# Mixer start-up: the small per-channel vectors are loaded as rows and turned on TensorE, with the constant waits and first-group order rearranged

A Trainium2 kernel in raw Bass, reviewed for correctness before it was run.

## The reference

~~~python
import jax, jax.numpy as jnp
from jax import lax
import numpy as np
D_MODEL = 1024
BATCH = 1
SEQ = 2048
DEPTH = 1
HEAD_DIM = 64
ATTN_WIDTH = D_MODEL // 2
N_HEADS = ATTN_WIDTH // HEAD_DIM
N_KV_HEADS = 2
KV_GROUP = N_HEADS // N_KV_HEADS
KV_WIDTH = N_KV_HEADS * HEAD_DIM
WINDOW = 128
ATTN_BLOCK = 128
ROPE_THETA = 10000.0
NEG_INF = -1e30
LRU_WIDTH = D_MODEL - ATTN_WIDTH
LRU_BLOCKS = 8
LRU_BLOCK_DIM = LRU_WIDTH // LRU_BLOCKS
CONV_WIDTH = 4
LRU_C = 8.0
MIX_WIDTH = ATTN_WIDTH + LRU_WIDTH
IN_WIDTH = ATTN_WIDTH + 2 * KV_WIDTH + 2 * LRU_WIDTH
N_EXPERTS = 64
TOP_K = 8
N_GROUPS = 8
TOPK_GROUPS = 4
D_EXPERT = D_MODEL // 4
ROUTED_SCALE = 2.5
MOE_BLOCK = 128
ALPHA = (2.0 * DEPTH) ** 0.25
BETA = (8.0 * DEPTH) ** -0.25
NORM_EPS = 1e-5
kernel_name = "hymba_swa_rglru_moe_deepnorm"
def _layernorm(z, g, b):
    z32 = z.astype(jnp.float32)
    mu = z32.mean(-1, keepdims=True)
    var = jnp.square(z32 - mu).mean(-1, keepdims=True)
    out = (z32 - mu) * lax.rsqrt(var + NORM_EPS) * g.astype(jnp.float32) + b.astype(jnp.float32)
    return out.astype(z.dtype)
def _rmsnorm(z, g):
    z32 = z.astype(jnp.float32)
    return z32 * lax.rsqrt(jnp.square(z32).mean(-1, keepdims=True) + NORM_EPS) * g.astype(jnp.float32)
def _rope_tables(seq):
    pos = jnp.arange(seq, dtype=jnp.float32)
    inv_freq = ROPE_THETA ** (-jnp.arange(0, HEAD_DIM, 2, dtype=jnp.float32) / HEAD_DIM)
    ang = pos[:, None] * inv_freq[None, :]
    return jnp.cos(ang), jnp.sin(ang)
def _rope(t, cos, sin):
    t32 = t.astype(jnp.float32)
    t1, t2 = jnp.split(t32, 2, axis=-1)
    c = cos[None, :, None, :]
    s = sin[None, :, None, :]
    return jnp.concatenate([t1 * c - t2 * s, t2 * c + t1 * s], axis=-1)
def _sliding_window_attention(q, k, v, sinks):
    bsz, seq = q.shape[0], q.shape[1]
    nb = seq // ATTN_BLOCK
    qb = q.reshape(bsz, nb, ATTN_BLOCK, N_KV_HEADS, KV_GROUP, HEAD_DIM)
    def band(t):
        tp = jnp.pad(t.astype(jnp.float32), ((0, 0), (ATTN_BLOCK, 0), (0, 0), (0, 0)))
        tp = tp.reshape(bsz, nb + 1, ATTN_BLOCK, N_KV_HEADS, HEAD_DIM)
        return jnp.concatenate([tp[:, :-1], tp[:, 1:]], axis=2)
    kb, vb = band(k), band(v)
    logits = jnp.einsum('bnqhgd,bnkhd->bnhgqk', qb, kb) * (HEAD_DIM ** -0.5)
    blk = jnp.arange(nb)[:, None]
    qpos = blk * ATTN_BLOCK + jnp.arange(ATTN_BLOCK)[None, :]
    kpos = (blk - 1) * ATTN_BLOCK + jnp.arange(2 * ATTN_BLOCK)[None, :]
    diff = qpos[:, :, None] - kpos[:, None, :]
    allowed = (diff >= 0) & (diff < WINDOW) & (kpos[:, None, :] >= 0)
    logits = jnp.where(allowed[None, :, None, None], logits, NEG_INF)
    sink = sinks.astype(jnp.float32).reshape(1, 1, N_KV_HEADS, KV_GROUP, 1, 1)
    m = jnp.maximum(logits.max(-1, keepdims=True), sink)
    p = jnp.exp(logits - m)
    denom = p.sum(-1, keepdims=True) + jnp.exp(sink - m)
    out = jnp.einsum('bnhgqk,bnkhd->bnqhgd', p / denom, vb)
    return out.reshape(bsz, seq, ATTN_WIDTH)
def _causal_depthwise_conv(xr, conv_w, conv_b):
    out = lax.conv_general_dilated(
        xr, conv_w[:, None, :], window_strides=(1,), padding=[(CONV_WIDTH - 1, 0)],
        dimension_numbers=('NWC', 'WIO', 'NWC'), feature_group_count=LRU_WIDTH)
    return out + conv_b
def _rg_lru(xr, w_rg, b_rg, w_ig, b_ig, lam):
    bsz, seq = xr.shape[0], xr.shape[1]
    xb = xr.reshape(bsz, seq, LRU_BLOCKS, LRU_BLOCK_DIM)
    r = jax.nn.sigmoid(jnp.einsum('bsni,nij->bsnj', xb, w_rg).reshape(bsz, seq, LRU_WIDTH) + b_rg)
    i = jax.nn.sigmoid(jnp.einsum('bsni,nij->bsnj', xb, w_ig).reshape(bsz, seq, LRU_WIDTH) + b_ig)
    log_a = -LRU_C * r * jax.nn.softplus(-lam)
    a = jnp.exp(log_a)
    inp = jnp.sqrt(-jnp.expm1(2.0 * log_a)) * (i * xr)
    def combine(left, right):
        a1, b1 = left
        a2, b2 = right
        return a1 * a2, a2 * b1 + b2
    _, h = lax.associative_scan(combine, (a, inp), axis=1)
    return h
def _hybrid_mixer(x, w_in, conv_w, conv_b, w_rg, b_rg, w_ig, b_ig, lam, sinks, g_attn, g_lru, w_out, cos, sin):
    bsz, seq, _ = x.shape
    f32 = jnp.float32
    u = x @ w_in
    q, k, v, xr, yg = jnp.split(
        u, [ATTN_WIDTH, ATTN_WIDTH + KV_WIDTH, ATTN_WIDTH + 2 * KV_WIDTH,
            ATTN_WIDTH + 2 * KV_WIDTH + LRU_WIDTH], axis=-1)
    q = _rope(q.reshape(bsz, seq, N_HEADS, HEAD_DIM), cos, sin)
    k = _rope(k.reshape(bsz, seq, N_KV_HEADS, HEAD_DIM), cos, sin)
    v = v.reshape(bsz, seq, N_KV_HEADS, HEAD_DIM)
    attn = _sliding_window_attention(q, k, v, sinks)
    xc = _causal_depthwise_conv(xr.astype(f32), conv_w.astype(f32), conv_b.astype(f32))
    hr = _rg_lru(xc, w_rg.astype(f32), b_rg.astype(f32), w_ig.astype(f32), b_ig.astype(f32), lam.astype(f32))
    lru = jax.nn.gelu(yg.astype(f32)) * hr
    mixed = jnp.concatenate([_rmsnorm(attn, g_attn), _rmsnorm(lru, g_lru)], axis=-1).astype(x.dtype)
    return mixed @ w_out
def _moe(h, w_router, e_bias, w_gate, w_up, w_down, ws_gate, ws_up, ws_down):
    bsz, seq, dm = h.shape
    f32 = jnp.float32
    n_tok = bsz * seq
    hf = h.reshape(n_tok, dm)
    scores = jax.nn.sigmoid(hf.astype(f32) @ w_router.astype(f32))
    sel = scores + e_bias.astype(f32)
    grp = sel.reshape(n_tok, N_GROUPS, N_EXPERTS // N_GROUPS)
    group_score = lax.top_k(grp, 2)[0].sum(-1)
    gidx = lax.top_k(group_score, TOPK_GROUPS)[1]
    gmask = jax.nn.one_hot(gidx, N_GROUPS, dtype=f32).sum(1) > 0
    emask = jnp.repeat(gmask, N_EXPERTS // N_GROUPS, axis=-1)
    _, idx = lax.top_k(jnp.where(emask, sel, -jnp.inf), TOP_K)
    wts = jnp.take_along_axis(scores, idx, axis=-1)
    wts = wts / wts.sum(-1, keepdims=True) * ROUTED_SCALE
    n_pairs = n_tok * TOP_K
    n_rows = (-(-n_pairs // MOE_BLOCK)) * MOE_BLOCK + N_EXPERTS * MOE_BLOCK
    n_blocks = n_rows // MOE_BLOCK
    flat_e = idx.reshape(-1).astype(jnp.int32)
    flat_tok = jnp.arange(n_pairs, dtype=jnp.int32) // TOP_K
    flat_w = wts.reshape(-1)
    order = jnp.argsort(flat_e, stable=True)
    sorted_e = flat_e[order]
    counts = jnp.bincount(flat_e, length=N_EXPERTS)
    padded = (counts + MOE_BLOCK - 1) // MOE_BLOCK * MOE_BLOCK
    pad_end = jnp.cumsum(padded)
    pad_start = pad_end - padded
    sort_start = jnp.cumsum(counts) - counts
    dest = pad_start[sorted_e] + (jnp.arange(n_pairs, dtype=jnp.int32) - sort_start[sorted_e])
    row_token = jnp.full((n_rows,), n_tok, jnp.int32).at[dest].set(flat_tok[order])
    row_weight = jnp.zeros((n_rows,), f32).at[dest].set(flat_w[order])
    block_expert = jnp.minimum(
        jnp.searchsorted(pad_end, jnp.arange(n_blocks) * MOE_BLOCK, side='right'), N_EXPERTS - 1)
    hp = jnp.concatenate([hf, jnp.zeros((1, dm), hf.dtype)], axis=0)
    def body(acc, blk):
        toks, bw, e = blk
        xb = hp[toks]
        yb = (jax.nn.silu(xb @ w_gate[e]) * (xb @ w_up[e])) @ w_down[e]
        return acc.at[toks].add(yb.astype(f32) * bw[:, None]), None
    acc0 = jnp.zeros((n_tok + 1, dm), f32)
    acc, _ = lax.scan(body, acc0, (row_token.reshape(n_blocks, MOE_BLOCK),
                                   row_weight.reshape(n_blocks, MOE_BLOCK), block_expert))
    shared = (jax.nn.silu(hf @ ws_gate) * (hf @ ws_up)) @ ws_down
    return (acc[:n_tok] + shared.astype(f32)).astype(h.dtype).reshape(bsz, seq, dm)
def setup_inputs(seed: int = 0) -> dict:
    key = jax.random.key(seed)
    ks = jax.random.split(key, 32)
    L = DEPTH
    f32 = jnp.float32
    def nrm(k, shape, scale):
        return jax.random.normal(k, shape, f32) * scale
    u = jax.random.uniform(ks[8], (L, LRU_WIDTH), f32, minval=0.9, maxval=0.999)
    s = u ** (1.0 / LRU_C)
    lam = jnp.log(s) - jnp.log1p(-s)
    return {
        "x": nrm(ks[0], (BATCH, SEQ, D_MODEL), 1.0),
        "w_in": nrm(ks[1], (L, D_MODEL, IN_WIDTH), D_MODEL ** -0.5),
        "conv_w": nrm(ks[2], (L, CONV_WIDTH, LRU_WIDTH), CONV_WIDTH ** -0.5),
        "conv_b": nrm(ks[3], (L, LRU_WIDTH), 0.02),
        "w_rg": nrm(ks[4], (L, LRU_BLOCKS, LRU_BLOCK_DIM, LRU_BLOCK_DIM), LRU_BLOCK_DIM ** -0.5),
        "b_rg": nrm(ks[5], (L, LRU_WIDTH), 0.02),
        "w_ig": nrm(ks[6], (L, LRU_BLOCKS, LRU_BLOCK_DIM, LRU_BLOCK_DIM), LRU_BLOCK_DIM ** -0.5),
        "b_ig": nrm(ks[7], (L, LRU_WIDTH), 0.02),
        "lam": lam,
        "sinks": nrm(ks[9], (L, N_HEADS), 0.5),
        "g_attn": 1.0 + nrm(ks[10], (L, ATTN_WIDTH), 0.02),
        "g_lru": 1.0 + nrm(ks[11], (L, LRU_WIDTH), 0.02),
        "w_out": nrm(ks[12], (L, MIX_WIDTH, D_MODEL), MIX_WIDTH ** -0.5 * BETA),
        "ln1_g": 1.0 + nrm(ks[13], (L, D_MODEL), 0.02),
        "ln1_b": nrm(ks[14], (L, D_MODEL), 0.02),
        "w_router": nrm(ks[15], (L, D_MODEL, N_EXPERTS), D_MODEL ** -0.5),
        "e_bias": nrm(ks[16], (L, N_EXPERTS), 0.01),
        "w_gate": nrm(ks[17], (L, N_EXPERTS, D_MODEL, D_EXPERT), D_MODEL ** -0.5),
        "w_up": nrm(ks[18], (L, N_EXPERTS, D_MODEL, D_EXPERT), D_MODEL ** -0.5),
        "w_down": nrm(ks[19], (L, N_EXPERTS, D_EXPERT, D_MODEL), D_EXPERT ** -0.5 * BETA),
        "ws_gate": nrm(ks[20], (L, D_MODEL, D_EXPERT), D_MODEL ** -0.5),
        "ws_up": nrm(ks[21], (L, D_MODEL, D_EXPERT), D_MODEL ** -0.5),
        "ws_down": nrm(ks[22], (L, D_EXPERT, D_MODEL), D_EXPERT ** -0.5 * BETA),
        "ln2_g": 1.0 + nrm(ks[23], (L, D_MODEL), 0.02),
        "ln2_b": nrm(ks[24], (L, D_MODEL), 0.02),
    }
def reference(x, w_in, conv_w, conv_b, w_rg, b_rg, w_ig, b_ig, lam, sinks, g_attn, g_lru, w_out,
              ln1_g, ln1_b, w_router, e_bias, w_gate, w_up, w_down, ws_gate, ws_up, ws_down, ln2_g, ln2_b):
    cos, sin = _rope_tables(x.shape[1])
    h = x
    for l in range(DEPTH):
        mix = _hybrid_mixer(h, w_in[l], conv_w[l], conv_b[l], w_rg[l], b_rg[l], w_ig[l], b_ig[l],
                            lam[l], sinks[l], g_attn[l], g_lru[l], w_out[l], cos, sin)
        h = _layernorm(ALPHA * h + mix, ln1_g[l], ln1_b[l])
        ffn = _moe(h, w_router[l], e_bias[l], w_gate[l], w_up[l], w_down[l], ws_gate[l], ws_up[l], ws_down[l])
        h = _layernorm(ALPHA * h + ffn, ln2_g[l], ln2_b[l])
    return h
_drawn_inputs = setup_inputs
def setup_inputs(seed=0):
    import zlib
    import numpy as np
    out = dict(_drawn_inputs(seed))
    spreads = {}
    factors = {'b_rg': 4.924, 'b_ig': 4.215, 'sinks': 4.88, 'ln2_g': 2.912, 'ln2_b': 2.849}
    for name, (base, spread) in spreads.items():
        noise = np.random.default_rng([zlib.crc32(name.encode()), seed]).standard_normal(out[name].shape)
        drawn = base * np.exp(spread * noise) if base else spread * noise
        out[name] = __import__('jax').numpy.asarray(drawn.astype(out[name].dtype))
    for name, factor in factors.items():
        out[name] = (out[name] * factor).astype(out[name].dtype)
    return out
~~~

## The kernel before

This version passed the check below.

Parts that the change does not touch are left out, as marked.

~~~python
from contextlib import ExitStack
import numpy as np
import concourse.bass as bass
from concourse import mybir
P = 128
D = 1024
SEQ = 2048
TILES = SEQ // P
KC = D // P
HD = 64
HEADS = 8
KVH = 2
ATT = 512
LRU = 512
LC = LRU // P
TAPS = 4
IN_W = 1792
Q_COL, KV_COL, XR_COL, YG_COL = 0, 512, 768, 1280
GROUP = 4
GT = GROUP * P
GROUPS = TILES // GROUP
EXPERTS = 64
TOP_K = 8
EGROUPS = 8
EG_SIZE = EXPERTS // EGROUPS
TOPK_GROUPS = 4
FE = 256
ROUTED_SCALE = 2.5
BLOCKS = SEQ * TOP_K // P + EXPERTS
ROW_W = D + EXPERTS
ROWS = SEQ + P
ALPHA = 2.0 ** 0.25
EPS = 1e-5
NEG = -1e30
LRU_C = 8.0
W_SLOTS = 2
AHEAD = 4
EARLY = 8
HT_AHEAD = 6
TURN = 2
BUNCH = 8
WO_EARLY = 2
WORDS = BLOCKS + AHEAD
NEXT_BIT, RANK_BIT, FIRST_BIT = 6, 12, 19
F = mybir.dt.float32
FR = mybir.dt.float32r
I32 = mybir.dt.int32
U32 = mybir.dt.uint32
ALU = mybir.AluOpType
ACT = mybir.ActivationFunctionType
AX = mybir.AxisListType
def carry_wait(eng, passed):
    eng.sem_inc(passed, 1)
class Bank:
    def __init__(self, ctx, nc, name, shape, sem):
        self.tile = ctx.enter_context(nc.psum_tensor(name, shape, F))
# ... lines 57 to 59 left out
class Use:
    def __init__(self, bank):
        self.bank, self.tile, self.number = bank, bank.tile, bank.uses
        bank.uses += 1
    def wait_free(self, eng):
        if self.number:
            eng.wait_ge(self.bank.done, self.number)
    def wait_full(self, eng):
        eng.wait_ge(self.bank.full, self.number + 1)
    def wait_done(self, eng):
        eng.wait_ge(self.bank.done, self.number + 1)
def bcast(ap, axis, n):
    pairs = [list(x) for x in ap.ap]
# ... lines 73 to 78 left out
def mixer(nc, x, w_in, conv_w, conv_b, w_rg, b_rg, w_ig, b_ig, lam, sinks, g_attn, g_lru,
# ... lines 80 to 83 left out
    with ExitStack() as ctx:
        def sb(name, shape, dt=F):
            return ctx.enter_context(nc.sbuf_tensor(name, shape, dt))
        def sem(name):
            spent.append(nc.alloc_semaphore(name=name))
# ... lines 89 to 91 left out
        XR = sb("XR", [P, LC, GT + TAPS - 1])
        XC = sb("XC", [P, LC, GT])
        RG = sb("RG", [P, LC, GT])
        A2 = sb("A2", [P, LC, GT])
        wr = sb("wr", [P, LC, P])
        wi = sb("wi", [P, LC, P])
        ident = sb("ident", [P, P])
        cos = sb("cos", [P, TILES, HD // 2])
        sin = sb("sin", [P, TILES, HD // 2])
        low = sb("low", [P, P], I32)
        keep = sb("keep", [P, 2, P])
        cw = sb("cw", [P, TAPS, LC])
        vecs = sb("vecs", [P, 6, LC])
        cb, brg, big, lamc, gat, glr = (vecs[:, i, :] for i in range(6))
        sp = sb("sp", [P, 8, LC])
        nsink = sb("nsink", [P, HEADS])
        first = sb("first", [P, 1])
        tiny = sb("tiny", [P, 1])
        ones = sb("ones", [P, 1])
        carry = sb("carry", [P, LC])
        R0 = sb("R0", [P, 10, HD])
        R1 = sb("R1", [P, 10, HD])
        QK = sb("QK", [P, 5, 2, HD])
        qT = sb("qT", [P, 4, P])
        kT = sb("kT", [P, GROUP + 1, P])
        V = sb("V", [P, GROUP + 1, P])
        S = sb("S", [P, HEADS, P])
# ... lines 119 to 121 left out
        mx, nm, ds, es, den, dtot, rden = (small[:, i, :] for i in range(7))
        OSQ = QK[:].rearrange("p c j d -> p (c j d)")[:, 0:4 * P].rearrange("p (c n) -> p c n", c=4)
        OS2 = sb("OS2", [P, 2, P])
        osum = sb("osum", [P, GROUP, P])
        MT = sb("MT", [P, 4, P])
        psT = [Bank(ctx, nc, f"psT{i}", [P, 8, P], sem) for i in range(2)]
        psP = [Bank(ctx, nc, f"psP{i}", [P, 512], sem) for i in range(2)]
        psS = Bank(ctx, nc, "psS", [P, KVH, 2, 2 * P], sem)
        heads_of = [S[:].rearrange("p (j c) n -> p j c n", j=KVH)[:, :, 2 * r:2 * r + 2, :] for r in range(2)]
        names = [("x", t, 0) for t in range(GROUP)]
        for g in range(GROUPS):
            i = GROUP * g
            names += ([("p", i - 1)] if g else []) + [("qk", i), ("p", i), ("qk", i + 1)] + ([("ssq", g - 1)] if g else [])
            names += [("p", i + 1), ("qk", i + 2), ("p", i + 2), ("qk", i + 3)]
            names += [("x", t, g + 1) for t in range(GROUP)] if g < GROUPS - 1 else []
        names += [("p", TILES - 1), ("ssq", GROUPS - 1)]
        T = {name: Use(psT[k % 2]) for k, name in enumerate(names)}
        U = {}
        for g in range(GROUPS):
# ... lines 141 to 154 left out
        SC = [Use(psS) for _ in range(2 * TILES)]
# ... lines 156 to 164 left out
            return (A2 if g else XC)[:].rearrange("p c n -> p (c n)")[:, (t - 2) * D:(t - 1) * D]
        def raw_pieces(b):
            c = b % LC
            if b < LC:
                return [(slice(4 * h, 4 * h + 4), raw_xr[h](slice(0, 4), c)) for h in range(2)]
            if c < 2:
                return [(slice(0, KC), raw_yg01[:, :, c * P:(c + 1) * P])]
            return [(slice(4 * h, 4 * h + 4), raw_yg23[h][:, :, (c - 2) * P:(c - 1) * P]) for h in range(2)]
        consts_in = sem("consts_in")
        ident_lam_in = sem("ident_lam_in")
        wxr_in = sem("wxr_in")
        wyg01_in = sem("wyg01_in")
        wyg23_in = sem("wyg23_in")
        wq_in = sem("wq_in")
        wkv_in = sem("wkv_in")
        wqkv_hi = sem("wqkv_hi")
        wqkv_lo = sem("wqkv_lo")
        ring_hi = sem("ring_hi")
        ring_lo = sem("ring_lo")
# ... lines 184 to 210 left out
        less_s = sem("less_s")
        exp_s = sem("exp_s")
        den_s = sem("den_s")
        rd_s = sem("rd_s")
        pn_s = sem("pn_s")
        mt_s = sem("mt_s")
        os2_s = sem("os2_s")
        osum_s = sem("osum_s")
        att_out = sem("att_out")
        N_CONST = 16
        block = ctx.enter_context(nc.Block())
        @block.sync
        def _(sp_):
            w_v = w_in[0].rearrange("(k p) n -> p k n", p=P)
            def load_x(t, g):
                if g and t >= 2:
                    sp_.wait_ge(b_s, g)
                elif g == 1:
                    sp_.wait_ge(ring_lo, 8)
# ... lines 230 to 240 left out
            def load_wo(q):
                dst = wo_view(raw_gu)[:, 2 * q:2 * q + 2, :]
                if q >= 2:
                    sp_.dma_start(dst, w_out[0, 2 * q * P:(2 * q + 2) * P, :].rearrange("(k p) n -> p k n", p=P)).then_inc(wo_in[q], 16)
                    return
                for j in range(KVH):
                    rows = w_out[0, j * ATT // KVH:(j + 1) * ATT // KVH, :].rearrange("(c d) n -> d c n", d=HD)
                    sp_.dma_start(dst[j * HD:(j + 1) * HD], rows[:, 2 * q:2 * q + 2, :]).then_inc(wo_in[q], 16)
            def load_split(b, g):
                name, c = order[b - 2] if b >= 2 else order[b + 6]
                U[name, c, g if b >= 2 else g - 1].wait_full(sp_)
                sp_.wait_ge(ring_out[b % 2], 64)
                sp_.dma_start(wring[b % 2][:].bitcast(F), split_d[b]).then_inc(ring_in[b % 2], 16)
            sp_.dma_start(ident[:], ident_h).then_inc(ident_lam_in, 16)
            for t in range(GROUP):
                load_x(t, 0)
            for h, t_ in enumerate((RG, IG)):
                sp_.dma_start(t_[:], w_v[:, 4 * h:4 * h + 4, XR_COL:YG_COL]).then_inc(wxr_in, 16)
            with nc.allow_non_contiguous_dma("small constants"):
                for h in range(2):
                    sp_.dma_start(raw_q[h], w_v[:, 4 * h:4 * h + 4, :KV_COL]).then_inc(wq_in, 16)
                for h in range(2):
                    sp_.dma_start(raw_kv[h], w_v[:, 4 * h:4 * h + 4, KV_COL:XR_COL]).then_inc(wkv_in, 16)
                sp_.dma_start(cos[:], cos_h).then_inc(consts_in, 16)
                sp_.dma_start(sin[:], sin_h).then_inc(consts_in, 16)
                sp_.dma_start(low[:], mask_h).then_inc(consts_in, 16)
                sp_.dma_start(keep[:], maskf_h).then_inc(consts_in, 16)
                sp_.dma_start(cw[:], conv_w[0].rearrange("k (c p) -> p k c", p=P)).then_inc(consts_in, 16)
                for dst, v in ((cb, conv_b), (brg, b_rg), (big, b_ig), (glr, g_lru)):
                    sp_.dma_start(dst, v[0].rearrange("(c p) -> p c", p=P)).then_inc(consts_in, 16)
                for j in range(KVH):
                    sp_.dma_start(gat[j * HD:(j + 1) * HD, :],
                                  g_attn[0].rearrange("(j c d) -> j d c", j=KVH, d=HD)[j]).then_inc(consts_in, 16)
                sp_.dma_start(nsink[:], bcast(sinks[0], 0, P)).then_inc(consts_in, 16)
                sp_.wait_ge(zeroed, 2)
                for w_, t_ in ((w_rg, wr), (w_ig, wi)):
                    wv = w_[0].rearrange("(c h) i j -> h i c j", h=2)
                    for h in range(2):
                        sp_.dma_start(t_[h * HD:(h + 1) * HD, :, h * HD:(h + 1) * HD], wv[h]).then_inc(consts_in, 16)
                for h in range(2):
                    T["x", h, 0].wait_full(sp_)
                    sp_.dma_start(raw_yg23[h], w_v[:, 4 * h:4 * h + 4, YG_COL + 2 * P:]).then_inc(wyg23_in, 16)
# ... lines 283 to 327 left out
        def _(pool):
# ... lines 329 to 332 left out
            nc.gpsimd.memset(carry[:], 0.0).then_inc(carry_s, 1)
            nc.gpsimd.memset(XR[:, :, 0:TAPS - 1], 0.0).then_inc(halo, 1)
            nc.gpsimd.memset(tiny[:], 1e-30).then_inc(zeroed, 1)
            nc.gpsimd.memset(ones[:], 1.0).then_inc(zeroed, 1)
# ... lines 337 to 358 left out
                    if c == 2:
                        pool.wait_ge(lrsum_s, 2 * g + 1)
                    nc.gpsimd.tensor_tensor(A2[:, 0, :], A2[:, 0, :], A2[:, c, :], ALU.add).then_inc(lrsum_s, 1)
                if g < GROUPS - 1:
                    add_squares(GROUP * g + GROUP - 1)
        @block.scalar
        def _(act):
            with nc.allow_non_contiguous_dma("small constants"):
                act.dma_start(lamc, lam[0].rearrange("(c p) -> p c", p=P)).then_inc(ident_lam_in, 16)
            act.wait_ge(ident_lam_in, 32)
            nc.scalar.activation(sp[:, 0, :], lamc, ACT.Abs).then_inc(setup_act, 1)
            act.wait_ge(setup_act, 1)
            nc.scalar.activation(sp[:, 1, :], sp[:, 0, :], ACT.Exp, scale=-1.0).then_inc(setup_act, 1)
            act.wait_ge(setup_act, 2)
            nc.scalar.activation(sp[:, 2, :], sp[:, 1, :], ACT.Ln, bias=1.0).then_inc(setup_act, 1)
            nc.scalar.activation(sp[:, 3, :], lamc, ACT.Relu, scale=-1.0).then_inc(setup_act, 1)
            act.wait_ge(zeroed, 5)
            def evac_x(t, g):
                u = T["x", t, g]
                u.wait_full(act)
                nc.scalar.activation(xT[0][:, :, t * P:(t + 1) * P], u.tile[:], ACT.Copy).then_inc(xhi_s, 1)
            def high_block(b):
                if b < LC:
# ... lines 382 to 392 left out
            def high_qkv():
                act.wait_ge(wq_in, 32)
                for h in range(2):
                    nc.scalar.activation(wqkv[0][:, 4 * h:4 * h + 4, :KV_COL], raw_q[h], ACT.Copy).then_inc(wqkv_hi, 1)
                act.wait_ge(wkv_in, 32)
                for h in range(2):
                    nc.scalar.activation(wqkv[0][:, 4 * h:4 * h + 4, KV_COL:], raw_kv[h], ACT.Copy).then_inc(wqkv_hi, 1)
            def evac_xr(c, g):
                u = U["xr", c, g]
                u.wait_full(act)
                act.wait_ge(halo, g + 1)
                nc.scalar.activation(XR[:, c, TAPS - 1:], u.tile[:], ACT.Copy).then_inc(u.bank.done, 1)
            def sigmoid(name, dst, bias, c, g):
                u = U[name, c, g]
                u.wait_full(act)
                if g:
                    act.wait_ge(lr_s, LC * g)
                else:
                    act.wait_ge(ring_lo, LC)
                nc.scalar.activation(dst[:, c, :], u.tile[:], ACT.Sigmoid, bias=bias[:, c:c + 1]).then_inc(u.bank.done, 1)
            def decays(g):
                if g:
                    T["ssq", g - 1].wait_done(act)
                else:
                    act.wait_ge(ring_lo, LC + 2)
                act.wait_ge(setup_dve, 3)
                for c in range(LC):
                    U["rg", c, g].wait_done(act)
# ... lines 421 to 426 left out
            def gelu(c, g):
                u = U["yg", c, g]
                u.wait_full(act)
                act.wait_ge(ix_s, g + 1)
                nc.scalar.activation(XC[:, c, :], u.tile[:], ACT.Gelu_apprx_tanh).then_inc(u.bank.done, 1)
            def lr_square(c, g):
                act.wait_ge(lr_s, LC * g + c + 1)
                nc.scalar.activation(A2[:, c, :], XC[:, c, :], ACT.Square).then_inc(lrsq_s, 1)
            def evac_qk(i):
# ... lines 436 to 438 left out
                if i % GROUP == GROUP - 1:
                    nc.scalar.activation(kT[:, 0, :], u.tile[:, 4, :], ACT.Copy)
                nc.scalar.activation(kT[:, i % GROUP + 1, :], u.tile[:, 4, :], ACT.Copy).then_inc(u.bank.done, 1)
            def previous(i, r):
                SC[2 * i + r].wait_full(act)
# ... lines 444 to 449 left out
                nc.scalar.activation(es, ds, ACT.Exp)
                act.wait_ge(less_s, i + 1)
                nc.scalar.activation(Pr[:], S[:], ACT.Exp).then_inc(exp_s, 1)
            def square_o(i):
                u = U["pv", i]
                act.wait_ge(mt_s, i + 1)
                if i:
                    act.wait_ge(os2_s, i)
                nc.scalar.activation(OSQ.rearrange("p c n -> p (c n)"), u.tile[:], ACT.Square).then_inc(u.bank.done, 1)
            for t in range(GROUP):
                evac_x(t, 0)
            high_block(0)
            high_block(1)
            high_qkv()
            for g in range(GROUPS):
                i = GROUP * g
                if g:
                    exps(i - 1)
                    evac_xr(0, g)
                    for c in range(LC):
# ... lines 470 to 482 left out
                else:
# ... lines 484 to 486 left out
                    high_block(3)
                    act.wait_ge(consts_in, 16 * N_CONST)
                    evac_qk(0)
                    previous(0, 0)
# ... lines 491 to 538 left out
            for c in range(KC):
                act.wait_ge(wo_in[c // 2], 32 if c < 4 else 16)
                nc.scalar.activation(wo_hi[:, c, :], wo_view(raw_gu)[:, c, :], ACT.Copy).then_inc(wohi_s, 1)
            square_o(TILES - 1)
        @block.vector
        def _(dve):
            def low_x(t, g):
                u = T["x", t, g]
                dve.wait_ge(xhi_s, GROUP * g + t + 1)
                at = slice(t * P, (t + 1) * P)
                nc.vector.tensor_tensor(xT[1][:, :, at], u.tile[:], xT[0][:, :, at], ALU.subtract).then_inc(u.bank.done, 1)
            def low_block(b):
                dve.wait_ge(ring_hi, b + 1)
                for ks, raw in raw_pieces(b):
                    m = nc.vector.tensor_tensor(wring[b % 2][:, 1, ks, :], raw, wring[b % 2][:, 0, ks, :], ALU.subtract)
                m.then_inc(ring_lo, 1)
            def low_qkv():
                for n in range(4):
                    raw, cols = (raw_q, slice(0, KV_COL)) if n < 2 else (raw_kv, slice(KV_COL, XR_COL))
                    ks = slice(4 * (n % 2), 4 * (n % 2) + 4)
                    dve.wait_ge(wqkv_hi, n + 1)
                    nc.vector.tensor_tensor(wqkv[1][:, ks, cols], raw[n % 2], wqkv[0][:, ks, cols],
                                            ALU.subtract).then_inc(wqkv_lo, 1)
            for t in range(GROUP):
                low_x(t, 0)
            low_block(0)
            low_block(1)
            low_qkv()
            dve.wait_ge(consts_in, 16 * N_CONST)
            dve.wait_ge(setup_act, 4)
            nc.vector.tensor_tensor(sp[:, 4, :], sp[:, 2, :], sp[:, 3, :], ALU.add).then_inc(setup_dve, 1)
            dve.wait_ge(setup_dve, 1)
            nc.vector.tensor_scalar(nsink[:], nsink[:], -1.0, None, ALU.mult)
            nc.vector.tensor_scalar(sp[:, 5, :], sp[:, 4, :], -LRU_C, None, ALU.mult)
            nc.vector.tensor_scalar(sp[:, 6, :], sp[:, 4, :], -2 * LRU_C, None, ALU.mult).then_inc(setup_dve, 1)
            nc.vector.tensor_scalar(sp[:, 7, :], sp[:, 4, :], LRU_C, None, ALU.mult).then_inc(setup_dve, 1)
            dve.wait_ge(setup_dve, 3)
            def convolve(c, g):
                U["xr", c, g].wait_done(dve)
                if g:
                    dve.wait_ge(lru_out, 16 * GROUP * g)
                nc.vector.tensor_scalar(XC[:, c, :], XR[:, c, 0:GT], cw[:, 0, c:c + 1], cb[:, c:c + 1],
                                        ALU.mult, ALU.add).then_inc(conv_s, 1)
                for k in range(1, TAPS):
                    dve.wait_ge(conv_s, TAPS * (LC * g + c) + k)
                    nc.vector.scalar_tensor_tensor(out=XC[:, c, :], in0=XR[:, c, k:k + GT], scalar=cw[:, k, c:c + 1],
                                                   in1=XC[:, c, :], op0=ALU.mult, op1=ALU.add).then_inc(conv_s, 1)
            def keep_halo(g):
                dve.wait_ge(conv_s, TAPS * LC * (g + 1))
                nc.vector.tensor_copy(XR[:, :, 0:TAPS - 1], XR[:, :, GT:GT + TAPS - 1]).then_inc(halo, 1)
            def gated_input(g):
                for c in range(LC):
# ... lines 591 to 614 left out
            def lru_norm(c, g):
                dve.wait_ge(lrsq_s, LC * g + c + 1)
                nc.vector.tensor_scalar(XC[:, c, :], XC[:, c, :], glr[:, c:c + 1], None, ALU.mult).then_inc(lrT_s, 1)
            def rope_part(part, i):
                name, lo, nh = (("q", 0, HEADS), ("kv", HEADS, KVH))[part]
# ... lines 620 to 630 left out
                if part:
                    if i % GROUP == GROUP - 1:
                        nc.vector.tensor_copy(V[:, 0, :], u.tile[:, P:2 * P])
                    last = nc.vector.tensor_copy(V[:, i % GROUP + 1, :], u.tile[:, P:2 * P])
                last.then_inc(u.bank.done, 1)
            def rope(i):
                rope_part(0, i)
                rope_part(1, i)
# ... lines 639 to 648 left out
            def current(i, r):
                dve.wait_ge(prev_s, 2 * i + r + 1)
                nc.vector.copy_predicated(heads_of[r], bcast(bcast(low[:], 1, 2), 1, KVH),
                                          psS.tile[:, :, :, P:2 * P]).then_inc(psS.done, 1)
            def scores_max(i):
                dve.wait_ge(psS.done, 2 * i + 2)
                nc.vector.tensor_reduce(mx, S[:], AX.X, ALU.max).then_inc(mx_s, 1)
                dve.wait_ge(mx_s, i + 1)
# ... lines 657 to 660 left out
                dve.wait_ge(nm_s, i + 1)
                nc.vector.tensor_tensor(ds, nm, nsink[:], ALU.subtract).then_inc(ds_s, 1)
                nc.vector.scalar_tensor_tensor(out=S[:], in0=S[:], scalar=HD ** -0.5, in1=bcast(nm, 2, P),
                                               op0=ALU.mult, op1=ALU.add).then_inc(less_s, 1)
# ... lines 665 to 673 left out
            def evac_p(i):
                u = T["p", i]
                u.wait_full(dve)
                nc.vector.tensor_tensor(PTc[:], u.tile[:], bcast(keep[:, 0, :], 1, HEADS), ALU.mult)
                nc.vector.tensor_tensor(PTp[:], u.tile[:], bcast(keep[:, 1, :], 1, HEADS), ALU.mult).then_inc(u.bank.done, 1)
            def evac_o(i):
                u = U["pv", i]
# ... lines 681 to 685 left out
            def sums(g):
                u = T["ssq", g]
                u.wait_full(dve)
                nc.vector.tensor_copy(ssl[:, g * GROUP:(g + 1) * GROUP], u.tile[:, 0, 0:GROUP])
                nc.vector.tensor_copy(ssa[:, g * GROUP:(g + 1) * GROUP], u.tile[:, 0, GROUP:2 * GROUP]).then_inc(u.bank.done, 1)
            def after_turn(i):
                evac_p(i)
                evac_o(i)
            for g in range(GROUPS):
# ... lines 695 to 705 left out
                    convolve(1, g)
                    divide(i)
                    convolve(2, g)
                    rope(i + 1)
                    after_turn(i)
                    current(i + 1, 0)
                else:
                    convolve(0, 0)
                    low_block(2)
                    low_block(3)
                    rope(0)
                    current(0, 0)
                    convolve(1, 0)
                    current(0, 1)
                    scores_max(0)
                    convolve(2, 0)
                    low_block(4)
                    divide(0)
                    rope(1)
                    after_turn(0)
# ... lines 726 to 778 left out
        def _(pe):
# ... lines 780 to 782 left out
            def project_T(b, g, part=whole):
# ... lines 784 to 804 left out
                if part[1] == len(passes):
                    m.then_inc(u.bank.full, 1)
            def qkv(i):
                t = i % GROUP
                for name, col, n, pieces in (("q", Q_COL, ATT, 2), ("kv", KV_COL, 2 * P, 4)):
# ... lines 810 to 813 left out
                    for p, (w, x_, k) in enumerate(passes):
                        if i == 0 and p == KC:
                            pe.wait_ge(wqkv_lo, pieces)
                        m = nc.tensor.matmul(u.tile[:, 0:n], xT[x_][:, k, t * P:(t + 1) * P], wqkv[w][:, k, col:col + n],
                                             start=(p == 0), stop=(p == len(passes) - 1))
                    m.then_inc(u.bank.full, 1)
            def gates(g):
                for c in range(LC):
                    pe.wait_ge(conv_s, TAPS * (LC * g + c + 1))
                    for name, w in (("rg", wr), ("ig", wi)):
                        u = U[name, c, g]
                        u.wait_free(pe)
                        nc.tensor.matmul(u.tile[:], w[:, c, :], XC[:, c, :], start=True, stop=True).then_inc(u.bank.full, 1)
            def turn_qk(i):
                u = T["qk", i]
                pe.wait_ge(rope_s, i + 1)
                u.wait_free(pe)
                for c in range(5):
                    m = nc.tensor.transpose(u.tile[:, c, :], QK[:, c, :, :].rearrange("p j d -> p (j d)"), ident[:])
                m.then_inc(u.bank.full, 1)
            def scores(i, r):
                T["qk", i].wait_done(pe)
# ... lines 836 to 840 left out
                for e in range(2):
                    for j in range(KVH):
                        m = nc.tensor.matmul(u.tile[:, j, e, :], qT[j * HD:(j + 1) * HD, 2 * r + e, :],
                                             kT[j * HD:(j + 1) * HD, t:t + 2, :].rearrange("p a b -> p (a b)"),
                                             start=True, stop=True)
                m.then_inc(u.bank.full, 1)
            def turn_p(i):
                u = T["p", i]
                pe.wait_ge(pn_s, i + 1)
                u.wait_free(pe)
                for h in range(HEADS):
                    m = nc.tensor.transpose(u.tile[:, h, :], Pr[:, h, :], ident[:])
                m.then_inc(u.bank.full, 1)
            def pv(i):
                T["p", i].wait_done(pe)
# ... lines 856 to 858 left out
                for keys, left, opens in ((PTp, V[:, t, :], True), (PTc, V[:, t + 1, :], False)):
                    for j in range(KVH):
                        m = nc.tensor.matmul(u.tile[j * HD:(j + 1) * HD, :], left[:, j * HD:(j + 1) * HD],
                                             keys[:, 4 * j:4 * j + 4, :].rearrange("p c n -> p (c n)"),
                                             start=opens, stop=not opens)
                m.then_inc(u.bank.full, 1)
            def turn_x(t, g):
                u = T["x", t, g]
                pe.wait_ge(x_in[t], 16 * (g + 1))
                u.wait_free(pe)
                for k in range(KC):
                    m = nc.tensor.transpose(u.tile[:, k, :], x_tile(t, g)[:, k * P:(k + 1) * P], ident[:])
                m.then_inc(u.bank.full, 1)
            def ssq(g):
                u = T["ssq", g]
# ... lines 874 to 884 left out
                if g == GROUPS - 1:
                    U["pv", TILES - 1].wait_done(pe)
                    for c in range(4):
                        m = nc.tensor.matmul(u.tile[:, 0, 2 * GROUP - 1:2 * GROUP], OSQ[:, c, :], ones[:, 0:1],
                                             start=(c == 0), stop=(c == 3))
                m.then_inc(u.bank.full, 1)
            def tile(i, first_filler, second_filler):
                qkv(i)
# ... lines 893 to 896 left out
                if i:
                    pv(i - 1)
                scores(i, 0)
                second_filler()
                scores(i, 1)
            def halves(b, g):
                return lambda: project_T(b, g, early), lambda: project_T(b, g, late)
            def none():
                pass
            for t in range(GROUP):
                turn_x(t, 0)
            for g in range(GROUPS):
                i = GROUP * g
                project_T(0, g)
                if g:
                    tile(i, *halves(1, g))
                    project_T(2, g)
                    tile(i + 1, *halves(3, g))
                    ssq(g - 1)
                else:
# ... lines 917 to 919 left out
                    tile(1, none, none)
                    pe.wait_ge(consts_in, 16 * N_CONST)
                gates(g)
                tile(i + 2, *halves(4, g))
# ... lines 924 to 981 left out
def output_and_route(nc, passed, x, w_out, ln1_g, ln1_b, w_router, e_bias, ident_h, before_h, mixed, ssa, ssl,
                     htab, hT_d, mask, cum, raw_gu, raw_d, wo_hi, wo_lo, early, prefetch, row_out, hT_out, wt_out, acc, kept_out, spent):
    wohi_s, wolo_s, mixed_in = early[1:]
    HALF = KC // 2
    used_up = []
    routes = [(t, 2) for t in range(0, TILES, 2)]
    with ExitStack() as ctx:
        def sb(name, shape, dt=F):
            return ctx.enter_context(nc.sbuf_tensor(name, shape, dt))
        def ps(name, shape):
            return ctx.enter_context(nc.psum_tensor(name, shape, F))
        def sem(name):
            used_up.append(nc.alloc_semaphore(name=name))
# ... lines 995 to 1061 left out
        def _(sp):
# ... lines 1063 to 1085 left out
            with nc.allow_non_contiguous_dma("small constants"):
                sp.dma_start(wr[:], w_router[0].rearrange("(k p) n -> p k n", p=P)).then_inc(consts_in, 16)
                sp.dma_start(ident[:], ident_h).then_inc(consts_in, 16)
                sp.dma_start(before[:], bcast(before_h, 0, P)).then_inc(consts_in, 16)
                sp.dma_start(gain[:], bcast(ln1_g[0], 0, P)).then_inc(consts_in, 16)
                sp.dma_start(bias[:], bcast(ln1_b[0], 0, P)).then_inc(consts_in, 16)
                sp.dma_start(ebias[:], bcast(bcast(e_bias[0], 0, 2), 0, P)).then_inc(consts_in, 16)
            load_x(1)
            sp.wait_ge(wolo_s, KC)
# ... lines 1095 to 1127 left out
        def _(act):
            def high(n):
                act.wait_ge(mixed_in[n % 2], 16 * (n // 2 + 1))
                if n >= 2:
                    act.wait_ge(projL_s, n - 1)
                nc.scalar.activation(mT_hi[n % 2][:], mT[n % 2][:], ACT.Copy).then_inc(mhi_s, 1)
            def scale_x(n):
                act.wait_ge(xt_in[n % 2], 16 * (n // 2 + 1))
                nc.scalar.activation(xt[n % 2][:], xt[n % 2][:], ACT.Copy, scale=ALPHA).then_inc(xa_s, 1)
            def turned(n):
                act.wait_ge(hTps_s, n + 1)
                if n >= 2:
                    act.wait_ge(hT_out[n % 2], 16 * (n // 2))
                nc.scalar.activation(hT[n % 2][:], psT[:], ACT.Copy).then_inc(hT_s, 1)
            def keep(n):
                act.wait_ge(h_s, n + 1)
                if n >= EARLY + 2:
                    act.wait_ge(kept_out[n % 2], 16 * ((n - EARLY) // 2))
                nc.scalar.activation(kept[n % 2][:], h[n % 2][:], ACT.Copy, scale=ALPHA).then_inc(kept_s, 1)
            def scores(n):
                r = n // 2
# ... lines 1149 to 1167 left out
        def _(dve):
            done = [0]
            def link(ins):
                done[0] += 1
                ins.then_inc(chain_s, 1)
                dve.wait_ge(chain_s, done[0])
            def low(n):
                dve.wait_ge(mhi_s, n + 1)
# ... lines 1176 to 1210 left out
            def group_scores(r):
                t, w = routes[r]
                G = w * EGROUPS
# ... lines 1214 to 1231 left out
            def allowed(r):
                w = routes[r][1]
                G = w * EGROUPS
# ... lines 1235 to 1264 left out
            dve.wait_ge(consts_set, 6)
            dve.wait_ge(consts_in, 16 * 6)
            low(1)
            add_attention(0)
# ... lines 1269 to 1291 left out
        def _(pe):
# ... lines 1293 to 1325 left out
            def turn(n):
                pe.wait_ge(consts_in, 16 * 6)
                pe.wait_ge(h_s, n + 1)
                if n:
# ... lines 1330 to 1350 left out
def place_and_share(nc, ident_h, tri_h, token_h, blockno_h, iota_h, pad_h, mask, cum, dpf, dbf, tv, table, n_turns, idx,
                    shared_in, raw_gu, raw_d, htab, hT_d, acc, prefetch_first, prefetch_second, row_out, hT_out, wt_out, kept_out, spent):
    with ExitStack() as ctx:
        def sb(name, shape, dt=F):
            return ctx.enter_context(nc.sbuf_tensor(name, shape, dt))
        def ps(name, shape):
            return ctx.enter_context(nc.psum_tensor(name, shape, F))
        def sem(name):
            return ctx.enter_context(nc.semaphore(name))
        BF = mybir.dt.bfloat16
# ... lines 1361 to 1371 left out
        OP = [sb(f"OP{i}", [P, TOP_K, P], FR) for i in range(2)]
        OB = [sb(f"OB{i}", [P, TOP_K, BLOCKS], FR) for i in range(2)]
# ... lines 1374 to 1399 left out
        H = [sb(f"H4_{i}", [P, FE]) for i in range(2)]
# ... lines 1401 to 1446 left out
        PIECES = len(gu_pieces) + len(d_pieces)
        block = ctx.enter_context(nc.Block())
        @block.sync
        def _(sp):
# ... lines 1451 to 1463 left out
            load_hT(0)
            sp.dma_start(trif[:], tri_h[:, 0, :]).then_inc(consts_in, 16)
            load_hT(1)
            sp.dma_start(ident[:], ident_h).then_inc(consts_in, 16)
            load_h(0)
            load_h(1)
# ... lines 1470 to 1502 left out
        def _(act):
            nc.scalar.activation(cumb[:], cum[:], ACT.Copy).then_inc(cast_s, 1)
            def high(n):
                act.wait_ge(hT_in[n % 2], 16 * (n // 2 + 1))
# ... lines 1507 to 1766 left out
def experts(nc, passed, w_gate, w_up, w_down, ident_h, htab, acc, table, n_turns, idx, wgu, wd, loaded, y, si, added,
            prefetch_shared, prefetch_hT):
    with ExitStack() as ctx:
        def sb(name, shape, dt=F):
            return ctx.enter_context(nc.sbuf_tensor(name, shape, dt))
        def ps(name, shape):
            return ctx.enter_context(nc.psum_tensor(name, shape, F))
        def sem(name):
            return ctx.enter_context(nc.semaphore(name))
        HALF = KC // 2
# ... lines 1777 to 1786 left out
        H = [sb(f"H5_{i}", [P, FE]) for i in range(2)]
# ... lines 1788 to 1839 left out
        GU_SPLITS = 2
# ... lines 1841 to 2135 left out
def share_and_norm(nc, passed, ident_h, ln2_g, ln2_b, hT_d, acc, out, raw_gu, raw_d, shared_in, hT_in, n_turns, added):
    LATE = TILES - EARLY
    with ExitStack() as ctx:
        def sb(name, shape, dt=F):
            return ctx.enter_context(nc.sbuf_tensor(name, shape, dt))
        def ps(name, shape):
            return ctx.enter_context(nc.psum_tensor(name, shape, F))
        def sem(name):
            return ctx.enter_context(nc.semaphore(name))
# ... lines 2145 to 2151 left out
        H = [sb(f"H6_{i}", [P, FE]) for i in range(2)]
# ... lines 2153 to 2202 left out
        PIECES = len(gu_pieces) + len(d_pieces)
# ... lines 2204 to 2459 left out
def decoder_layer(nc, x, w_in, conv_w, conv_b, w_rg, b_rg, w_ig, b_ig, lam, sinks, g_attn, g_lru, w_out,
                  ln1_g, ln1_b, w_router, e_bias, w_gate, w_up, w_down, ws_gate, ws_up, ws_down, ln2_g, ln2_b,
                  ident_h, cos_h, sin_h, mask_h, maskf_h, before_h, tri_h, token_h, blockno_h, iota_h, pad_h, out):
    mixed = nc.dram_tensor("mixed", [TILES, P, KC, P], F).ap()
    split_d = nc.dram_tensor("split_d", [2 * LC, P, 2, KC, P], F).ap()
    htab = nc.dram_tensor("htab", [ROWS, ROW_W], F).ap()
    hT_d = nc.dram_tensor("hT_d", [TILES, P, KC, P], F).ap()
    acc = nc.dram_tensor("acc", [ROWS, D], F).ap()
    with ExitStack() as ctx:
        def sb(name, shape, dt=F):
            return ctx.enter_context(nc.sbuf_tensor(name, shape, dt))
# ... lines 2471 to 2475 left out
        passed = ctx.enter_context(nc.semaphore("passed"))
        with ExitStack() as under:
            def sbu(name, shape, dt, side):
                return under.enter_context(nc.sbuf_tensor(name, shape, dt, side=side))
            wqkv_hi = sbu("wqkv_hi", [P, KC, XR_COL], FR, "left")
            IG = sbu("IG", [P, LC, GT], F, "left")
            wring = [sbu(f"wring{i}", [P, 2, KC, P], FR, "left") for i in range(2)]
            A = sbu("A", [P, LC, GT], F, "right")
# ... lines 2484 to 2488 left out
        early = ([ctx.enter_context(nc.semaphore(f"wo_in{i}")) for i in range(KC // 2)],
                 ctx.enter_context(nc.semaphore("wohi_s")), ctx.enter_context(nc.semaphore("wolo_s")),
                 [ctx.enter_context(nc.semaphore(f"mixed_in{i}")) for i in range(2)])
        out_weights = ExitStack()
        wo_hi, wo_lo = (out_weights.enter_context(nc.sbuf_tensor(n, [P, KC, D], FR, side="right")) for n in ("wo_hi", "wo_lo"))
# ... lines 2494 to 2496 left out
        loaded = [ctx.enter_context(nc.semaphore(n)) for n in ("gate_in", "up_in", "down_in")]
        shared_in = ctx.enter_context(nc.semaphore("shared_in"))
        hT_in = [ctx.enter_context(nc.semaphore(f"hT6_in{i}")) for i in range(HT_AHEAD)]
        kept_out = [ctx.enter_context(nc.semaphore(f"kept_out{i}")) for i in range(2)]
        added = [ctx.enter_context(nc.semaphore(f"added{i}")) for i in range(2)]
        row_out = [ctx.enter_context(nc.semaphore(f"row_out{i}")) for i in range(2)]
        hT_out = [ctx.enter_context(nc.semaphore(f"hT_out{i}")) for i in range(2)]
        wt_out = [ctx.enter_context(nc.semaphore(f"wt_out{i}")) for i in range(2)]
# ... lines 2505 to 2517 left out
        with ExitStack() as routing:
            def sbr(name, shape):
                return routing.enter_context(nc.sbuf_tensor(name, shape, F))
# ... lines 2521 to 2556 left out
_INS = ["x", "w_in", "conv_w", "conv_b", "w_rg", "b_rg", "w_ig", "b_ig", "lam", "sinks", "g_attn", "g_lru", "w_out",
        "ln1_g", "ln1_b", "w_router", "e_bias", "w_gate", "w_up", "w_down", "ws_gate", "ws_up", "ws_down",
        "ln2_g", "ln2_b"]
_OUTS = [((1, SEQ, D), "float32")]
def kernel(**inputs):
# ... lines 2562 to 2568 left out
    for name in _INS + list(consts):
        a = _np.ascontiguousarray(inputs[name] if name in inputs else consts[name])
        arrays[f"in_{name}_dram"] = a
        args.append(nc.dram_tensor(f"in_{name}_dram", a.shape, _mybir.dt.from_np(a.dtype), kind="ExternalInput").ap())
    for i, (shape, dtype) in enumerate(_OUTS):
        dt = _mybir.dt.from_np(_np.dtype(dtype))
        args.append(nc.dram_tensor(f"out_{i}_dram", shape, dt, kind="ExternalOutput").ap())
# ... lines 2576 to 2580 left out
~~~

## The change

The mixer's convolution taps, biases and norm gains were fetched by many DMAs with four-byte runs. This version loads them as contiguous 128-element rows into one 36-row tile from the scalar queue, transposes that tile once on TensorE between the first x tiles, and evacuates it into `vecs`. VectorE then no longer waits for all constants before its start-up work. It waits for the remaining nine just before the first `rope`, where the sinks are also negated.

~~~diff
--- before.py
+++ after.py
@@ -99,11 +99,13 @@
         cos = sb("cos", [P, TILES, HD // 2])
         sin = sb("sin", [P, TILES, HD // 2])
         low = sb("low", [P, P], I32)
         keep = sb("keep", [P, 2, P])
-        cw = sb("cw", [P, TAPS, LC])
-        vecs = sb("vecs", [P, 6, LC])
-        cb, brg, big, lamc, gat, glr = (vecs[:, i, :] for i in range(6))
+        rows = sb("rows", [(TAPS + 5) * LC, P])
+        vecs = sb("vecs", [P, TAPS + 5, LC])
+        cw = vecs[:, 0:TAPS, :]
+        cb, brg, big, gat, glr = (vecs[:, TAPS + i, :] for i in range(5))
+        lamc = sb("lamc", [P, LC])[:]
         sp = sb("sp", [P, 8, LC])
         nsink = sb("nsink", [P, HEADS])
         first = sb("first", [P, 1])
         tiny = sb("tiny", [P, 1])
@@ -127,9 +129,9 @@
         psT = [Bank(ctx, nc, f"psT{i}", [P, 8, P], sem) for i in range(2)]
         psP = [Bank(ctx, nc, f"psP{i}", [P, 512], sem) for i in range(2)]
         psS = Bank(ctx, nc, "psS", [P, KVH, 2, 2 * P], sem)
         heads_of = [S[:].rearrange("p (j c) n -> p j c n", j=KVH)[:, :, 2 * r:2 * r + 2, :] for r in range(2)]
-        names = [("x", t, 0) for t in range(GROUP)]
+        names = [("x", 0, 0), ("x", 1, 0), ("vecs",), ("x", 2, 0), ("x", 3, 0)]
         for g in range(GROUPS):
             i = GROUP * g
             names += ([("p", i - 1)] if g else []) + [("qk", i), ("p", i), ("qk", i + 1)] + ([("ssq", g - 1)] if g else [])
             names += [("p", i + 1), ("qk", i + 2), ("p", i + 2), ("qk", i + 3)]
@@ -170,8 +172,9 @@
             if c < 2:
                 return [(slice(0, KC), raw_yg01[:, :, c * P:(c + 1) * P])]
             return [(slice(4 * h, 4 * h + 4), raw_yg23[h][:, :, (c - 2) * P:(c - 1) * P]) for h in range(2)]
         consts_in = sem("consts_in")
+        rows_in = sem("rows_in")
         ident_lam_in = sem("ident_lam_in")
         wxr_in = sem("wxr_in")
         wyg01_in = sem("wyg01_in")
         wyg23_in = sem("wyg23_in")
@@ -216,9 +219,9 @@
         mt_s = sem("mt_s")
         os2_s = sem("os2_s")
         osum_s = sem("osum_s")
         att_out = sem("att_out")
-        N_CONST = 16
+        N_CONST = 9
         block = ctx.enter_context(nc.Block())
         @block.sync
         def _(sp_):
             w_v = w_in[0].rearrange("(k p) n -> p k n", p=P)
@@ -264,14 +267,8 @@
                 sp_.dma_start(cos[:], cos_h).then_inc(consts_in, 16)
                 sp_.dma_start(sin[:], sin_h).then_inc(consts_in, 16)
                 sp_.dma_start(low[:], mask_h).then_inc(consts_in, 16)
                 sp_.dma_start(keep[:], maskf_h).then_inc(consts_in, 16)
-                sp_.dma_start(cw[:], conv_w[0].rearrange("k (c p) -> p k c", p=P)).then_inc(consts_in, 16)
-                for dst, v in ((cb, conv_b), (brg, b_rg), (big, b_ig), (glr, g_lru)):
-                    sp_.dma_start(dst, v[0].rearrange("(c p) -> p c", p=P)).then_inc(consts_in, 16)
-                for j in range(KVH):
-                    sp_.dma_start(gat[j * HD:(j + 1) * HD, :],
-                                  g_attn[0].rearrange("(j c d) -> j d c", j=KVH, d=HD)[j]).then_inc(consts_in, 16)
                 sp_.dma_start(nsink[:], bcast(sinks[0], 0, P)).then_inc(consts_in, 16)
                 sp_.wait_ge(zeroed, 2)
                 for w_, t_ in ((w_rg, wr), (w_ig, wi)):
                     wv = w_[0].rearrange("(c h) i j -> h i c j", h=2)
@@ -364,8 +361,16 @@
         @block.scalar
         def _(act):
             with nc.allow_non_contiguous_dma("small constants"):
                 act.dma_start(lamc, lam[0].rearrange("(c p) -> p c", p=P)).then_inc(ident_lam_in, 16)
+                act.dma_start(rows[0:TAPS * LC, :], conv_w[0].rearrange("k (c p) -> (k c) p", p=P)).then_inc(rows_in, 16)
+                for i, v in ((0, conv_b), (1, b_rg), (2, b_ig), (4, g_lru)):
+                    at = (TAPS + i) * LC
+                    act.dma_start(rows[at:at + LC, :], v[0].rearrange("(c p) -> c p", p=P)).then_inc(rows_in, 16)
+                at = (TAPS + 3) * LC
+                for j in range(KVH):
+                    act.dma_start(rows[at:at + LC, j * HD:(j + 1) * HD],
+                                  g_attn[0].rearrange("(j c d) -> j c d", j=KVH, d=HD)[j]).then_inc(rows_in, 16)
             act.wait_ge(ident_lam_in, 32)
             nc.scalar.activation(sp[:, 0, :], lamc, ACT.Abs).then_inc(setup_act, 1)
             act.wait_ge(setup_act, 1)
             nc.scalar.activation(sp[:, 1, :], sp[:, 0, :], ACT.Exp, scale=-1.0).then_inc(setup_act, 1)
@@ -455,10 +460,18 @@
                 act.wait_ge(mt_s, i + 1)
                 if i:
                     act.wait_ge(os2_s, i)
                 nc.scalar.activation(OSQ.rearrange("p c n -> p (c n)"), u.tile[:], ACT.Square).then_inc(u.bank.done, 1)
-            for t in range(GROUP):
-                evac_x(t, 0)
+            def evac_vecs():
+                u = T["vecs",]
+                u.wait_full(act)
+                nc.scalar.activation(vecs[:].rearrange("p v c -> p (v c)"), u.tile[:, 0, 0:(TAPS + 5) * LC],
+                                     ACT.Copy).then_inc(u.bank.done, 1)
+            evac_x(0, 0)
+            evac_x(1, 0)
+            evac_vecs()
+            evac_x(2, 0)
+            evac_x(3, 0)
             high_block(0)
             high_block(1)
             high_qkv()
             for g in range(GROUPS):
@@ -558,18 +571,19 @@
                     ks = slice(4 * (n % 2), 4 * (n % 2) + 4)
                     dve.wait_ge(wqkv_hi, n + 1)
                     nc.vector.tensor_tensor(wqkv[1][:, ks, cols], raw[n % 2], wqkv[0][:, ks, cols],
                                             ALU.subtract).then_inc(wqkv_lo, 1)
-            for t in range(GROUP):
-                low_x(t, 0)
+            low_x(0, 0)
+            low_x(1, 0)
+            T["vecs",].wait_done(dve)
+            low_x(2, 0)
+            low_x(3, 0)
             low_block(0)
             low_block(1)
             low_qkv()
-            dve.wait_ge(consts_in, 16 * N_CONST)
             dve.wait_ge(setup_act, 4)
             nc.vector.tensor_tensor(sp[:, 4, :], sp[:, 2, :], sp[:, 3, :], ALU.add).then_inc(setup_dve, 1)
             dve.wait_ge(setup_dve, 1)
-            nc.vector.tensor_scalar(nsink[:], nsink[:], -1.0, None, ALU.mult)
             nc.vector.tensor_scalar(sp[:, 5, :], sp[:, 4, :], -LRU_C, None, ALU.mult)
             nc.vector.tensor_scalar(sp[:, 6, :], sp[:, 4, :], -2 * LRU_C, None, ALU.mult).then_inc(setup_dve, 1)
             nc.vector.tensor_scalar(sp[:, 7, :], sp[:, 4, :], LRU_C, None, ALU.mult).then_inc(setup_dve, 1)
             dve.wait_ge(setup_dve, 3)
@@ -711,10 +725,13 @@
                     current(i + 1, 0)
                 else:
                     convolve(0, 0)
                     low_block(2)
+                    dve.wait_ge(consts_in, 16 * N_CONST)
+                    nc.vector.tensor_scalar(nsink[:], nsink[:], -1.0, None, ALU.mult).then_inc(setup_dve, 1)
+                    rope(0)
                     low_block(3)
-                    rope(0)
+                    dve.wait_ge(setup_dve, 4)
                     current(0, 0)
                     convolve(1, 0)
                     current(0, 1)
                     scores_max(0)
@@ -902,10 +919,19 @@
             def halves(b, g):
                 return lambda: project_T(b, g, early), lambda: project_T(b, g, late)
             def none():
                 pass
-            for t in range(GROUP):
-                turn_x(t, 0)
+            def turn_rows():
+                u = T["vecs",]
+                pe.wait_ge(rows_in, 16 * 7)
+                u.wait_free(pe)
+                n = (TAPS + 5) * LC
+                nc.tensor.transpose(u.tile[:, 0, 0:n], rows[:], ident[0:n, 0:n]).then_inc(u.bank.full, 1)
+            turn_x(0, 0)
+            turn_x(1, 0)
+            turn_rows()
+            turn_x(2, 0)
+            turn_x(3, 0)
             for g in range(GROUPS):
                 i = GROUP * g
                 project_T(0, g)
                 if g:
~~~

## The check

The check is the build for the chip, then a run in the instruction-level simulator with its race detector on. The run must end, and the outputs must be finite and agree with the reference within bounds. The ways it can end:

A. it passes
B. a data race: two accesses to the same memory (SBUF, PSUM or DRAM) that nothing orders, a PSUM bank conflict among them
C. a semaphore race: a wait that different increments can meet, or an increment or clear that is not ordered with a wait and can change what the wait sees
D. deadlock or hang: instructions wait on each other for ever, whether the build finds the cycle, the simulator stops, or the run times out
E. NaN or inf turns up in an output or on the way
F. wrong values: finite, but they differ from the reference by more than the check allows
G. a read of memory that was never written or still holds another tile's data, or an access out of bounds
H. the build refuses the kernel: no space, an operand or instruction that the hardware rules do not allow, or a check of the builder such as low-precision accumulation
I. the chip stops the program with an error

## The review, before the run

**Row layout.** `rows` has (4+5)·4 = 36 partitions.
- `conv_w` as `(k c) p` fills rows 0–15, and `conv_b`, `b_rg`, `b_ig` fill 16–27.
- `g_attn` fills 28–31 in two 64-column halves, and `g_lru` fills 32–35. Every byte is written.
- After the transpose, `vecs[p, v, c] = rows[4v+c, p]`, so `cw[:, k, c]` is `conv_w[k, 128c+p]`.
- `gat` is slot 3 and `glr` slot 4 on both sides. `gat[j*64+d, c]` matches the old load.

**DMA counts.**
- `rows_in` receives 1+4+2 = 7 increments of 16, and PE waits `16 * 7`.
- `consts_in` keeps cos, sin, low, keep, nsink and four gate-weight blocks. That is 9, equal to `N_CONST`.
- `ident_lam_in` still gets 32.

**PSUM banks.** The start-up uses are now x0→psT0, x1→psT1, vecs→psT0, x2→psT1, x3→psT0.
- `turn_rows` waits psT0.done ≥ 1, from `low_x(0)`, which itself follows ACT's read through `xhi_s`.
- `evac_vecs` waits psT0.full ≥ 2 and raises done to 2. x3 waits for done ≥ 2, and x2 waits psT1.done ≥ 1.
- qk0 still follows x2 on its bank and p0 still follows x3. From there the two banks are only exchanged.
- ACT and VectorE both raise psT0.done, but each increment follows from the previous use, so no wait can be met by the wrong one.
- Sync's `T["x", h, 0].wait_full` thresholds are still 1 on each bank.

**Start-up cycle.** DVE's `T["vecs",].wait_done(dve)` needs ACT, which needs PE, which needs `low_x(0)` and the row DMAs. Both come earlier in their queues. PE, ACT and DVE all take x0, x1, vecs, x2, x3 in the same order.

**Readers of `vecs`.**
- `convolve` and `lru_norm` on DVE come after the explicit wait.
- The sigmoids on ACT come after `evac_x(3, 0)`. Its full count implies PE saw psT0.done ≥ 2, so the same-engine read-after-write is also ordered by semaphore.

**`nsink`.**
- The negation is the fourth `setup_dve` increment, issued after `dve.wait_ge(setup_dve, 3)`. ACT's wait for 3 in `decays` therefore keeps its meaning.
- `dve.wait_ge(setup_dve, 4)` precedes `current(0, 0)` and `scores_max(0)`, so every read in the score code sees the negated value.

**Later constants wait.** cos and sin are first read in `rope(0)`, low in `current` and keep in `evac_p`, all after the moved wait. `convolve(0, 0)` needs only `vecs`, and the `sp` operations need only ACT's set-up.

**Least trusted: `rope(0)` now precedes `low_block(3)`.** This hangs if PE must finish `project_T(3, 0)` before `qkv(0)`, and those PE lines are not all shown.
- ACT's visible order is `high_block(3)`, the constants wait, then `evac_qk(0)`, with no room for `evac_xr(3, 0)` between.
- With two psP banks, a block 3 projected ahead of q and kv would need that evacuation before `rope(0)`, and the old version would already have hung.
- So `qkv(0)` very probably precedes block 3 and needs only work DVE has already done. `low_block(3)` still comes before `current(0, 0)`, so a filler that wants it is served.

**Operands.**
- The fp32 transpose takes [36,128] with a 36×36 identity into [128,36] fp32, inside one 2 KiB bank. ACT reads exactly the 36 columns written.
- DMAs may start at partition 28, and the PE operands start at partition 0.
- `cw` is now an access pattern, which is sliced as `cb` already was.
- `rows` inside `load_wo` is a local name and hides nothing that is needed there.

**Space.** `rows` reserves 512 bytes on every partition, and the other resized tiles cancel out. One semaphore is added. The hidden allocations leave a small risk of overflow or a repeated name.

**Numerics.** The values are moved, not recomputed.

Chances: A 88%, B 3%, C 1%, D 3%, E 0.5%, F 1%, G 0.5%, H 3%, I 0%.
Forecast: A.

## The result

The version passed the check. It also gave the right result on a Trainium2 chip.

## Which parts matter

Each of these was run through the same check:

- the change without its part at lines 268 to 368 (from `sp_.dma_start(cw[:], conv_w[0].rearrange("k (c p) -> p k c", p=P)).the`) of the kernel before: deadlocked ("DeadlockException: Deadlock detected! / simulate(): machine quiescent with 16 timeline(s) still parked — deadlock: /   core 0 I-1049: parked on SemWait { wait: SyncWait { sync_type: semaphore, id: 110, ant_name: Some("psT0_done"), wait_mode: sem_ge_imm, wait_value: Some(2), wait_reg: None }, receive_overhead_ns: 11 }")
- the change without its part at lines 459 to 563 (from `for t in range(GROUP):`) of the kernel before: deadlocked ("DeadlockException: Deadlock detected! / simulate(): machine quiescent with 42 timeline(s) still parked — deadlock: /   core 0 I-1049: parked on SemWait { wait: SyncWait { sync_type: semaphore, id: 135, ant_name: Some("xhi_s"), wait_mode: sem_ge_imm, wait_value: Some(4), wait_reg: None }, receive_overhead_ns: 7 }")
- the change without its part at lines 715 to 907 (from `low_block(3)`) of the kernel before: deadlocked ("DeadlockException: Deadlock detected! / simulate(): machine quiescent with 32 timeline(s) still parked — deadlock: /   core 0 I-1049: parked on SemWait { wait: SyncWait { sync_type: semaphore, id: 110, ant_name: Some("psT0_done"), wait_mode: sem_ge_imm, wait_value: Some(2), wait_reg: None }, receive_overhead_ns: 11 }")

## Why

The version passed, so what needs explaining is which lines carry it. Three runs with a part left out bear on the riskiest place, the shared PSUM banks.

**The new bank use.** `names` now starts x0, x1, vecs, x2, x3, taken alternately by `psT[k % 2]`. On psT0 the uses are x0 (number 0), vecs (1) and x3 (2). x1 and x2 use psT1. `wait_free` asks `done` for the use's number, `wait_full` and `wait_done` for one more.
- PE turns the rows after `done` ≥ 1, which `low_x(0, 0)` gives.
- ACT evacuates after `full` ≥ 2 and raises `done` to 2.
- PE's `turn_x(3, 0)` waits for that 2.

Each of the three engines must take its part in the use. Each run left out one link.

- **Row DMAs left out (lines 268 to 368).** Nothing adds to `rows_in`. PE stands at `pe.wait_ge(rows_in, 16 * 7)` in `turn_rows`, before `turn_x(2, 0)`. ACT stands in `evac_vecs` for `full` 2. DVE stands after `low_x(1, 0)` at `T["vecs",].wait_done(dve)`, for `done` 2, which agrees with the printed wait on `psT0_done`.
- **ACT and DVE order left out (459 to 563).** `evac_vecs` never runs, so `done` stays at 1 after `low_x(0, 0)`. PE has passed `turn_rows` and `turn_x(2, 0)` and waits at `turn_x(3, 0)` for 2. ACT, past its first three evacuations, waits in `evac_x(3, 0)` for `full` 3 from PE. DVE, past `low_x(2, 0)`, waits in `low_x(3, 0)` for `xhi_s` 4 from ACT, the printed wait. The next `done` increment on psT0 is the one at the end of that same `low_x(3, 0)`, so the circle closes.
- **PE and later DVE order left out (715 to 907).** `turn_rows` never runs. PE waits at `turn_x(3, 0)` for `done` 2. ACT, after `evac_x(1, 0)`, waits in `evac_vecs` for `full` 2, which only PE can give. DVE waits after `low_x(1, 0)` for `done` 2. The printed `psT0_done` wait of 2 fits PE or DVE.

**Readers of `vecs`.** DVE has its own wait before `convolve`. For ACT's sigmoids, `evac_x(3, 0)` waits for `full` 3, which PE raises only after seeing `done` 2. That chain would also cover DVE once `low_x(3, 0)` has run, so dropping DVE's explicit wait might change nothing. Not run.

**Counts.** `rows_in` gets 1 + 4 + 2 = 7 DMAs and PE waits for 112. `consts_in` lost 1 + 4 + 2 of its 16, leaving 9, which is `N_CONST`. Keeping 16 would leave each shown wait on it with a count that is never reached. Waiting for fewer than 112 would let PE read rows still in flight. Neither was run.

**Layout.** Row `4v + c` of `rows` becomes `vecs[:, v, c]`. `gat` is slot 3 and `glr` slot 4 on both the load and the view. A swap there would give finite wrong gains. Not run.

**`nsink`.** Its negation is the fourth `setup_dve` increment, and `dve.wait_ge(setup_dve, 4)` stands before `current(0, 0)`. ACT's wait for 3 in `decays` keeps its meaning because DVE has itself waited for 3 before this issue.

**Not settled.** The third run removed the `turn_rows` call together with the move of `rope(0)` ahead of `low_block(3)`, so it says nothing of that move alone. The pass shows the move does not hang, but the PE lines that fix the order of `qkv(0)` are left out. The change of `N_CONST` was not tried by itself either.

## On a chip

The version also gave the right result on a Trainium2 chip, so the simulator's pass is not the only evidence here. One right run still leaves other timings open: the Trainium skill's page "VectorE: DVE Perf Modes" states that a VectorE instruction may read stale what the one before it wrote when no semaphore orders the two. In the code, the new `nsink` write has such a wait, `dve.wait_ge(setup_dve, 4)`.

## The review in hindsight

The forecast of A was right. The deciding step was counting the uses of psT0 and psT1 with the new entry in `names`, and then checking that "PE, ACT and DVE all take x0, x1, vecs, x2, x3 in the same order". The three runs with a part left out all hang in this start-up sequence, so that check bore on lines the result depends on. It also traced how ACT's own reads of `vecs` are ordered through PE's wait for `done` 2.

It named `rope(0)` before `low_block(3)` as least trusted and argued from the visible ACT order. The pass agrees, but no run isolates that move, so the argument remains an inference.

One gap is real though harmless. The start-up wait on `consts_in` was removed from DVE, and the review listed cos, sin, low and keep but not the gate weights `wr` and `wi`, which stay under that semaphore. The shown line `pe.wait_ge(consts_in, 16 * N_CONST)` just before `gates(g)` closes this.

## What to carry to other kernels

When a new use is slipped into a list that hands out rotating PSUM banks, recount each later use's bank and number, and check that producer, evacuator and every waiting engine take it at the same place. Leaving out the inputs, the evacuation or the transpose each ended in a deadlock here. When DMAs move from one semaphore to another, recount both totals against every wait. The Trainium skill's page "DMA: Bandwidth & Descriptors" states that only the full 16 per DMA means its data has landed.
